# A change to a kernel

A Trainium2 kernel in Tile. Each change is traced through the code before it is run; then its result is given, and at the end why.

## The inputs

From the reference program:

~~~python
D_MODEL = 1024
BATCH = 1
SEQ = 256
DEPTH = 1
D_MIX = D_MODEL
D_SSM = D_MIX // 2
D_ATTN = D_MIX - D_SSM
SSM_GROUP = 16
N_SSM_GROUPS = D_SSM // SSM_GROUP
SSM_STATE = 64
DT_MIN = 1e-3
DT_MAX = 1e-1
HEAD_DIM = 64
N_HEADS = D_ATTN // HEAD_DIM
MOBA_BLOCK = 256
MOBA_TOPK = 3
Q_CHUNK = 16
D_FF = -(-8 * D_MODEL // (3 * 256)) * 256
RMS_EPS = 1e-6
kernel_name = "hybrid_s5_moba_block"
_first_inputs = setup_inputs
_narrow_inputs = setup_inputs
~~~

The reference program's inputs, by name, type and shape:

~~~text
x: float32 [1, 256, 1024]
g_pre_mix: float32 [1, 1024]
w_in: float32 [1, 1024, 2048]
ssm_a_re: float32 [1, 32, 64]
ssm_a_im: float32 [1, 32, 64]
ssm_log_dt: float32 [1, 32]
ssm_b_re: float32 [1, 32, 64, 16]
ssm_b_im: float32 [1, 32, 64, 16]
ssm_c_re: float32 [1, 32, 16, 64]
ssm_c_im: float32 [1, 32, 16, 64]
ssm_d: float32 [1, 32, 16]
w_glu: float32 [1, 512, 512]
b_glu: float32 [1, 512]
g_ssm_out: float32 [1, 512]
g_attn_out: float32 [1, 512]
w_out: float32 [1, 1024, 1024]
g_post_mix: float32 [1, 1024]
g_pre_ffn: float32 [1, 1024]
w_gate: float32 [1, 1024, 2816]
w_up: float32 [1, 1024, 2816]
w_down: float32 [1, 2816, 1024]
g_post_ffn: float32 [1, 1024]
~~~

## The kernel

This version passes the check below. Parts that the changes do not touch are left out, as marked.

~~~python
import math
from contextlib import ExitStack
import concourse.bass as bass
import concourse.tile as tile
from concourse import mybir
from concourse.masks import make_identity
from concourse._compat import with_exitstack
F32 = mybir.dt.float32
F32R = mybir.dt.float32r
I32 = mybir.dt.int32
AF = mybir.ActivationFunctionType
ALU = mybir.AluOpType
AX = mybir.AxisListType
P = 128
D = 1024
DH = 512
S = 256
NT = 2
NK = D // P
NH = 8
HD = 64
DFF = 2816
NG = DFF // 256
GP = 16
T4 = 4
NC = S // T4
EPS = 1e-6
RND = 12582912.0
NEG = -1.0e30
def _f32_parts(v, bits):
    parts = []
    for b in bits:
        e = math.floor(math.log2(abs(v))) + 1
        q = 2.0 ** (b - e)
        p = math.floor(v * q) / q
        parts.append(p)
        v -= p
    return parts + [v]
TWO_PI = _f32_parts(2.0 * math.pi, (11, 11))
TWO_PI[2] = 2.0 * math.pi - TWO_PI[0] - TWO_PI[1]
LN2 = [0.693145751953125, math.log(2.0) - 0.693145751953125]
@with_exitstack
def hybrid_layer_kernel(
    ctx: ExitStack,
    tc: tile.TileContext,
# ... lines 46 to 48 left out
    dbg=lambda name, ap: None,
):
    nc = tc.nc
    const = ctx.enter_context(tc.tile_pool(name="const", bufs=1))
    ring = ctx.enter_context(tc.tile_pool(name="ring", bufs=1))
    act = ctx.enter_context(tc.tile_pool(name="act", bufs=1))
    work = ctx.enter_context(tc.tile_pool(name="work", bufs=2))
    small = ctx.enter_context(tc.tile_pool(name="small", bufs=2))
    mixer = ExitStack()
    ssm = mixer.enter_context(tc.tile_pool(name="ssm", bufs=1))
    ps_a = ctx.enter_context(tc.tile_pool(name="ps_a", bufs=4, space=bass.MemoryType.PSUM))
    ps_w = ctx.enter_context(tc.tile_pool(name="ps_w", bufs=4, space=bass.MemoryType.PSUM))
    def bank(pool, name):
        return pool.tile([P, 512], F32, name=name, tag="b")
# ... lines 63 to 76 left out
        gs = slice(256 * g, 256 * (g + 1))
# ... lines 78 to 80 left out
    class Weights:
        def __init__(self, ahead):
            self.ahead, self.ready, self.made = ahead, {}, 0
        def make(self, n):
            while self.made < min(n, len(pieces)):
                src, nk = pieces[self.made]
                halves = []
                for h in range(2):
                    ks = slice(h * nk // 2, (h + 1) * nk // 2)
                    v = dict(k=nk // 2)
                    raw = ring.tile([P, 1024], F32, name="raw", tag="raw", bufs=3)
                    hi = ring.tile([P, 1024], F32R, name="w_hi", tag="w_hi", bufs=5)
                    lo = ring.tile([P, 1024], F32R, name="w_lo", tag="w_lo", bufs=5)
                    nc.sync.dma_start(out=raw.rearrange("p (k n) -> p k n", **v), in_=src[:, ks])
                    nc.scalar.copy(out=hi, in_=raw)
                    nc.vector.tensor_tensor(out=lo, in0=raw, in1=hi.bitcast(F32), op=ALU.subtract)
                    halves.append((hi.rearrange("p (k n) -> p k n", **v), lo.rearrange("p (k n) -> p k n", **v)))
                self.ready[self.made] = halves
                self.made += 1
        def get(self, i):
            self.make(i + 1 + self.ahead)
            per = []
            for hi, lo in self.ready.pop(i):
                per += [(hi[:, k], lo[:, k]) for k in range(hi.shape[1])]
            return per
    W = Weights(2)
    def split_out(hi, lo, src):
        nc.scalar.copy(out=hi, in_=src)
        nc.vector.tensor_tensor(out=lo, in0=src, in1=hi.bitcast(F32), op=ALU.subtract)
    def mm3(acc, lhs, rhs, start, stop):
        (ah, al), (bh, bl) = lhs, rhs
        nc.tensor.matmul(out=acc, lhsT=ah, rhs=bh, start=start, stop=False)
        nc.tensor.matmul(out=acc, lhsT=ah, rhs=bl, start=False, stop=False)
        nc.tensor.matmul(out=acc, lhsT=al, rhs=bh, start=False, stop=stop)
    x_v = x[0].rearrange("(t c j) d -> t j c d", t=NT, j=T4)
    out_v = out[0].rearrange("(t c j) d -> t j c d", t=NT, j=T4)
    x_sb = [act.tile([P, D], F32, name=f"x{t}") for t in range(NT)]
    for t in range(NT):
        for j in range(T4):
            (nc.sync if j % 2 == 0 else nc.scalar).dma_start(out=x_sb[t][32 * j:32 * j + 32, :], in_=x_v[t, j])
    par_a = ssm.tile([32, P], F32, name="par_a")
    par_b = ssm.tile([32, P], F32, name="par_b")
    gains = const.tile([32, P], F32, name="gains")
    ldt = ssm.tile([GP, 2], F32, name="ldt")
    nc.gpsimd.memset(gains, 0.0)
    pair = "(gp g) p -> gp (g p)"
    nc.gpsimd.dma_start(out=gains[0:8, :], in_=g_pre_mix[0].rearrange("(k p) -> k p", p=P))
    nc.gpsimd.dma_start(out=gains[8:12, :], in_=g_ssm_out[0].rearrange("(k p) -> k p", p=P))
    nc.gpsimd.dma_start(out=gains[12:16, :], in_=g_attn_out[0].rearrange("(k p) -> k p", p=P))
    nc.gpsimd.dma_start(out=par_a[0:GP, :], in_=ssm_a_re[0].rearrange(pair, g=2))
    nc.gpsimd.dma_start(out=par_a[GP:32, :], in_=ssm_a_im[0].rearrange(pair, g=2))
    nc.gpsimd.dma_start(out=ldt, in_=ssm_log_dt[0].rearrange("(gp g) -> gp g", g=2))
    for j in range(T4):
        nc.gpsimd.dma_start(out=par_b[GP:32, 32 * j:32 * j + 32], in_=ssm_d[0].rearrange(pair, g=2))
    b_nat = ssm.tile([32, 2048], F32, name="b_nat", tag="k8", bufs=4)
    c_nat = ssm.tile([32, 2048], F32, name="c_nat", tag="k8", bufs=4)
    trip = "(gp g) a b -> gp (g a b)"
    nc.gpsimd.dma_start(out=b_nat[0:GP, :], in_=ssm_b_re[0].rearrange(trip, g=2))
    nc.gpsimd.dma_start(out=b_nat[GP:32, :], in_=ssm_b_im[0].rearrange(trip, g=2))
    for row, c in ((0, ssm_c_re), (GP, ssm_c_im)):
        for g in range(2):
            nc.gpsimd.dma_start(out=c_nat[row:row + GP].rearrange("r (h g p) -> r g h p", h=16, g=2)[:, g],
                                in_=c[0].rearrange("(gp g) h p -> g gp h p", g=2)[g])
    ident = const.tile([P, P], F32, name="ident")
    make_identity(nc, ident)
    W.make(2)
    mask = const.tile([P, 2 * P], F32, name="mask")
    nc.gpsimd.memset(mask, 0.0)
    for j in range(T4):
        m = mask[32 * j:32 * j + 32, P:]
        nc.gpsimd.affine_select(out=m, in_=m, pattern=[[-1, T4], [-T4, 32]], compare_op=ALU.is_ge, fill=NEG,
                                base=j, channel_multiplier=T4)
    b_glu_sb = const.tile([P, DH], F32, name="b_glu_sb")
    nc.gpsimd.dma_start(out=b_glu_sb, in_=b_glu.broadcast_to([P, DH]))
    def rsqrt_mean(ssq, n, tag):
        v = small.tile([P, 1], F32, name="rs_v", tag=tag + "v")
        y = small.tile([P, 1], F32, name="rs_y", tag=tag + "y")
        q = small.tile([P, 1], F32, name="rs_q", tag=tag + "q")
        nc.vector.tensor_scalar(out=v, in0=ssq, scalar1=1.0 / n, scalar2=EPS, op0=ALU.mult, op1=ALU.add)
        nc.vector.tensor_scalar(out=y.bitcast(I32), in0=v.bitcast(I32), scalar1=1, scalar2=None,
                                op0=ALU.arith_shift_right)
        nc.vector.tensor_scalar(out=y.bitcast(I32), in0=y.bitcast(I32), scalar1=-1, scalar2=0x5F3759DF,
                                op0=ALU.mult, op1=ALU.add)
        for _ in range(3):
            nc.vector.tensor_tensor(out=q, in0=y, in1=y, op=ALU.mult)
            nc.vector.scalar_tensor_tensor(out=q, in0=q, scalar=-0.5, in1=v, op0=ALU.mult, op1=ALU.mult)
            nc.vector.scalar_tensor_tensor(out=y, in0=q, scalar=1.5, in1=y, op0=ALU.add, op1=ALU.mult)
        return y
    def transposed(src, t, dst_hi, dst_lo, nkt, gain=None):
        for k0 in range(0, nkt, 4):
            n = min(4, nkt - k0)
            tp = bank(ps_w, "tp")
            for i in range(n):
                nc.tensor.transpose(out=tp[:, 128 * i:128 * (i + 1)],
                                    in_=src[:, 128 * (k0 + i):128 * (k0 + i + 1)], identity=ident)
            if gain is None:
                v = tp[:, :128 * n].rearrange("p (k t) -> p k t", k=n)
                split_out(dst_hi[:, k0:k0 + n, 128 * t:128 * (t + 1)], dst_lo[:, k0:k0 + n, 128 * t:128 * (t + 1)], v)
            else:
                for i in range(n):
                    g = gain[:, k0 + i:k0 + i + 1]
                    hi = dst_hi[:, k0 + i, 128 * t:128 * (t + 1)]
                    lo = dst_lo[:, k0 + i, 128 * t:128 * (t + 1)]
                    v = tp[:, 128 * i:128 * (i + 1)]
                    nc.scalar.activation(out=hi, in_=v, func=AF.Copy, scale=g)
                    nc.vector.scalar_tensor_tensor(out=lo, in0=v, scalar=g, in1=hi.bitcast(F32),
                                                   op0=ALU.mult, op1=ALU.subtract)
    def sumsq(src, tag, n):
        s = small.tile([P, 1], F32, name="ssq", tag=tag)
        junk = ssm.tile([P, D], F32, name="junk", tag="k4", bufs=8)
        nc.scalar.activation(out=junk[:, :n], in_=src, func=AF.Square, accum_out=s)
        return s
    gt = bank(ps_w, "gt")
    nc.tensor.transpose(out=gt[:, 64:96], in_=gains, identity=ident[0:32, 0:32])
    nc.vector.tensor_copy(out=par_b[0:GP, :].rearrange("g (a p) -> g a p", a=2),
                          in_=ldt.unsqueeze(2).broadcast_to([GP, 2, 64]))
    nc.tensor.transpose(out=gt[:, 0:32], in_=par_a, identity=ident[0:32, 0:32])
    nc.tensor.transpose(out=gt[:, 32:64], in_=par_b, identity=ident[0:32, 0:32])
    par = const.tile([P, 96], F32, name="par")
    nc.vector.tensor_copy(out=par, in_=gt[:, 0:96])
    a_re, a_im, l_dt, d_sk = (par[:, 16 * i:16 * (i + 1)] for i in range(4))
    gain_pre, gain_ssm, gain_att = par[:, 64:72], par[:, 72:76], par[:, 76:80]
    dbg("par", par)
    xt_hi = act.tile([P, NK, S], F32R, name="xt_hi", tag="xt_hi")
    xt_lo = act.tile([P, NK, S], F32R, name="xt_lo", tag="xt_lo")
    for t in range(NT):
        r = rsqrt_mean(sumsq(x_sb[t], "ss0", D), D, "r0")
        xs = ssm.tile([P, D], F32, name="xs", tag="k4", bufs=8)
        nc.vector.tensor_scalar(out=xs, in0=x_sb[t], scalar1=r, scalar2=None, op0=ALU.mult)
        transposed(xs, t, xt_hi, xt_lo, NK, gain_pre)
    dbg("xt_hi", xt_hi.bitcast(F32)); dbg("xt_lo", xt_lo.bitcast(F32))
    def xs_pair(k, t):
        s = slice(128 * t, 128 * (t + 1))
        return xt_hi[:, k, s], xt_lo[:, k, s]
    def sm(name):
        return ssm.tile([P, GP], F32, name=name)
    def tt(out, a, b, op, eng=None):
        (eng or nc.vector).tensor_tensor(out=out, in0=a, in1=b, op=op)
    def stt(out, a, s, b, op0, op1):
        nc.vector.scalar_tensor_tensor(out=out, in0=a, scalar=s, in1=b, op0=op0, op1=op1)
    def ts(out, a, s1, s2, op0, op1):
        nc.vector.tensor_scalar(out=out, in0=a, scalar1=s1, scalar2=s2, op0=op0, op1=op1)
    half_pi = const.tile([P, 1], F32, name="half_pi")
    nc.vector.memset(half_pi, math.pi / 2)
    def exp_exact(out, src, n):
        a, k, r = sm(n + "a"), sm(n + "k"), sm(n + "r")
        ki = ssm.tile([P, GP], I32, name=n + "i")
# ... lines 228 to 255 left out
    lam_r = ssm.tile([P, T4, GP], F32, name="lam_r")
    lam_i = ssm.tile([P, T4, GP], F32, name="lam_i")
    tt(lam_r[:, 0], mag, cos_a, ALU.mult)
    tt(lam_i[:, 0], mag, sin_a, ALU.mult)
    def cmul(zr, zi, ar, ai, br, bi):
        tt(tmp, ar, br, ALU.mult)
        tt(tmp2, ai, bi, ALU.mult)
        tt(zr, tmp, tmp2, ALU.subtract)
        tt(tmp, ar, bi, ALU.mult)
        tt(tmp2, ai, br, ALU.mult)
        tt(zi, tmp, tmp2, ALU.add)
    for k, (i, j) in ((1, (0, 0)), (2, (1, 0)), (3, (1, 1))):
        cmul(lam_r[:, k], lam_i[:, k], lam_r[:, i], lam_i[:, i], lam_r[:, j], lam_i[:, j])
    lam_rn = ssm.tile([P, T4, GP], F32, name="lam_rn")
    lam_in = ssm.tile([P, T4, GP], F32, name="lam_in")
    ts(lam_rn, lam_r, -1.0, None, ALU.mult, ALU.bypass)
    ts(lam_in, lam_i, -1.0, None, ALU.mult, ALU.bypass)
    cf_r = ssm.tile([P, T4, GP], F32, name="cf_r")
    cf_i = ssm.tile([P, T4, GP], F32, name="cf_i")
# ... lines 275 to 284 left out
    tt(c_r, tmp, den, ALU.mult)
    tt(tmp, lam_i[:, 0], a_re, ALU.mult)
    tt(tmp2, nr, a_im, ALU.mult)
    tt(tmp, tmp, tmp2, ALU.subtract)
    tt(c_i, tmp, den, ALU.mult)
    for k in range(3):
        cmul(cf_r[:, 2 - k], cf_i[:, 2 - k], lam_r[:, k], lam_i[:, k], c_r, c_i)
    mag4 = sm("mag4")
    tt(mag4, mag, mag, ALU.mult)
    tt(mag4, mag4, mag4, ALU.mult)
    decay = ssm.tile([P, GP, NC], F32, name="decay")
    nc.gpsimd.tensor_copy(out=decay, in_=mag4.unsqueeze(2).broadcast_to([P, GP, NC]))
    nc.gpsimd.memset(decay[:, :, 0:1], 0.0)
    fr, fh = sm("fr"), sm("fh")
    ts(fr, red, 0.5 / math.pi, None, ALU.mult, ALU.bypass)
    ts(fh, fr, 3072.0, 3072.0, ALU.add, ALU.subtract)
    tt(fr, fr, fh, ALU.subtract)
    c4i = ssm.tile([P, NC], I32, name="c4i")
    c4 = ssm.tile([P, NC], F32, name="c4")
    nc.gpsimd.iota(c4i, pattern=[[T4, NC]], base=0, channel_multiplier=0)
    nc.vector.tensor_copy(out=c4, in_=c4i)
    pha = ssm.tile([P, GP, NC], F32, name="pha", tag="k4", bufs=8)
    phb = ssm.tile([P, GP, NC], F32, name="phb", tag="k4", bufs=8)
    phc = ssm.tile([P, GP, NC], F32, name="phc", tag="k4", bufs=8)
    c4b = c4.unsqueeze(1).broadcast_to([P, GP, NC])
    tt(pha, c4b, fh.unsqueeze(2).broadcast_to([P, GP, NC]), ALU.mult, nc.gpsimd)
    tt(phb, c4b, fr.unsqueeze(2).broadcast_to([P, GP, NC]), ALU.mult, nc.gpsimd)
    tt(phc, pha, phb, ALU.add, nc.gpsimd)
    ts(phc, phc, RND, RND, ALU.add, ALU.subtract)
    tt(pha, pha, phc, ALU.subtract)
    tt(pha, pha, phb, ALU.add)
    rot_c = ssm.tile([P, GP, NC], F32, name="rot_c")
    rot_s = ssm.tile([P, GP, NC], F32, name="rot_s")
    nc.scalar.activation(out=rot_s, in_=pha, func=AF.Sin, scale=2.0 * math.pi * (1.0 - 1e-7))
    nc.scalar.activation(out=phb, in_=pha, func=AF.Abs)
    nc.scalar.activation(out=rot_c, in_=phb, func=AF.Sin, scale=-2.0 * math.pi, bias=half_pi)
    b_ps, c_ps = bank(ps_w, "b_ps"), bank(ps_w, "c_ps")
    for h in range(16):
        nc.tensor.transpose(out=b_ps[:, 32 * h:32 * h + 32],
                            in_=b_nat.rearrange("r (q h) -> r h q", h=16)[:, h, :], identity=ident[0:32, 0:32])
    for h in range(16):
        nc.tensor.transpose(out=c_ps[:, 32 * h:32 * h + 32],
                            in_=c_nat[:, 128 * h:128 * (h + 1)], identity=ident[0:32, 0:32])
    b_sb = work.tile([P, 2, GP, 16], F32, name="b_sb", tag="k2", bufs=5)
    c_sb = work.tile([P, 2, GP, 16], F32, name="c_sb", tag="k2", bufs=5)
    nc.scalar.copy(out=b_sb, in_=b_ps.rearrange("p (h r g) -> p r g h", h=16, r=2))
    nc.scalar.copy(out=c_sb, in_=c_ps.rearrange("p (h r g) -> p r g h", h=16, r=2))
    bp_r = ssm.tile([P, GP, T4, 2, 16], F32, name="bp_r", tag="k8", bufs=4)
    bp_i = ssm.tile([P, GP, T4, 2, 16], F32, name="bp_i", tag="k8", bufs=4)
    cm_r = ssm.tile([P, GP, T4 + 1, 2, 16], F32, name="cm_r")
    cm_i = ssm.tile([P, GP, T4 + 1, 2, 16], F32, name="cm_i")
    for tl in (bp_r, bp_i, cm_r, cm_i):
        nc.gpsimd.memset(tl, 0.0)
    def expand(eng, m, wr, wi, zr, zi, op_r, op_i, t1, t2):
        shp = [P, T4, GP, 16]
        wide = lambda w: w.unsqueeze(3).broadcast_to(shp)
        mat = lambda n: m[:, n].unsqueeze(1).broadcast_to(shp)
        for (n1, w1), (n2, w2), z, op in (((0, wr), (1, wi), zr, op_r), ((0, wi), (1, wr), zi, op_i)):
            tt(t1, mat(n1), wide(w1), ALU.mult, eng)
            tt(t2, mat(n2), wide(w2), ALU.mult, eng)
            for g in range(2):
                hs = slice(64 * g, 64 * (g + 1))
                tt(z[hs, :, :, g, :].rearrange("p g j h -> p j g h"), t1[hs], t2[hs], op, eng)
    big = [P, T4, GP, 16]
    vt1 = ssm.tile(big, F32, name="vt1", tag="k4", bufs=8)
    vt2 = ssm.tile(big, F32, name="vt2", tag="k4", bufs=8)
    pt1 = ssm.tile(big, F32, name="pt1", tag="k4", bufs=8)
    pt2 = ssm.tile(big, F32, name="pt2", tag="k4", bufs=8)
# ... lines 353 to 356 left out
        nc.scalar.copy(out=cm_r[hs, :, 0, g, :], in_=c_sb[hs, 0])
        nc.scalar.mul(out=cm_i[hs, :, 0, g, :], in_=c_sb[hs, 1], mul=-1.0)
    dbg("bp_r", bp_r); dbg("cm_r", cm_r); dbg("cm_i", cm_i); dbg("rot_c", rot_c); dbg("rot_s", rot_s)
    bm_r = ssm.tile([P, GP, P], F32, name="bm_r", tag="k8", bufs=4)
    bm_i = ssm.tile([P, GP, P], F32, name="bm_i", tag="k8", bufs=4)
    for src, dst in ((bp_r, bm_r), (bp_i, bm_i)):
        for q in range(4):
            tp = bank(ps_w, "tp")
            for i in range(4):
                nc.tensor.transpose(out=tp[:, 128 * i:128 * (i + 1)],
                                    in_=src[:, 4 * q + i].rearrange("p j g h -> p (j g h)"), identity=ident)
            nc.scalar.copy(out=dst[:, 4 * q:4 * q + 4], in_=tp.rearrange("p (g q) -> p g q", g=4))
    toep = ssm.tile([P, GP, T4, 32], F32, name="toep")
    nc.gpsimd.memset(toep, 0.0)
    diag = ssm.tile([32, 4, 32], F32, name="diag")
    for q in range(4):
        kp = bank(ps_w, "kp")
        kv = kp[0:32].rearrange("a (g i h) -> a g i h", g=4, i=T4)
        for i in range(4):
            gp = 4 * q + i
            o = kp[0:32, 128 * i:128 * (i + 1)]
            for n, (b, c) in enumerate(((bp_r, cm_r), (bp_i, cm_i))):
                nc.tensor.matmul(out=o, lhsT=b[:, gp, 3].rearrange("p g h -> p (g h)"),
                                 rhs=c[:, gp, 0:4].rearrange("p k g h -> p (k g h)"),
                                 start=(i == 0 and n == 0), stop=(i == 3 and n == 1))
        tt(diag, ident[0:32, 0:32].unsqueeze(1).broadcast_to([32, 4, 32]),
           d_sk[0:32, 4 * q:4 * q + 4].unsqueeze(2).broadcast_to([32, 4, 32]), ALU.mult, nc.gpsimd)
        tt(kv[:, :, 0], kv[:, :, 0], diag, ALU.add)
        for j in range(T4):
            o = toep[32 * j:32 * j + 32, 4 * q:4 * q + 4, j:T4, :]
            if j % 2 == 0:
                nc.scalar.copy(out=o, in_=kv[:, :, 0:T4 - j])
            else:
                nc.vector.tensor_copy(out=o, in_=kv[:, :, 0:T4 - j])
    dbg("toep", toep); dbg("bm_r", bm_r); dbg("bm_i", bm_i)
    u_ps = [bank(ps_a, "u_ps") for _ in range(NT)]
    for hk in range(2):
        w = W.get(hk)
        for t in range(NT):
            for i in range(4):
                k = 4 * hk + i
                mm3(u_ps[t], xs_pair(k, t), w[i], k == 0, k == NK - 1)
    u_t = ssm.tile([P, NT, GP, 32], F32, name="u_t")
    for t in range(NT):
        nc.vector.transpose(out=u_t[:, t].rearrange("p g c -> p (g c)"), in_=u_ps[t])
    dbg("u_t", u_t)
    z_act = ssm.tile([P, NT, GP, 32], F32, name="z_act", tag="k4", bufs=8)
    HG = GP // 2
    k4 = lambda n: ssm.tile([P, GP, NC], F32, name=n, tag="k4", bufs=8)
    yr, yi, t1, t2, t3, t4 = (k4(n) for n in ("yr", "yi", "t1", "t2", "t3", "t4"))
    pv = lambda t: t.rearrange("p (g c) -> p g c", c=NC)
    fl = lambda t: t.rearrange("p g c -> p (g c)")
    for hf in range(2):
        gs = slice(HG * hf, HG * (hf + 1))
        s_r, s_i = bank(ps_w, "s_r"), bank(ps_w, "s_i")
        for i in range(HG):
            gp = HG * hf + i
            for sp, bm in ((s_r, bm_r), (s_i, bm_i)):
                nc.tensor.matmul(out=sp[:, NC * i:NC * (i + 1)], lhsT=bm[:, gp], rhs=u_t[:, :, gp, :],
# ... lines 416 to 423 left out
        for y in (yr, yi):
            nc.vector.tensor_tensor_scan(out=fl(y[:, gs]), data0=fl(decay[:, gs]), data1=fl(y[:, gs]), initial=0.0,
                                         op0=ALU.mult, op1=ALU.add)
        tt(t1[:, gs], yr[:, gs], rc, ALU.mult)
        tt(t2[:, gs], yi[:, gs], rs, ALU.mult)
        tt(t3[:, gs], yr[:, gs], rs, ALU.mult, nc.gpsimd)
        tt(t4[:, gs], yi[:, gs], rc, ALU.mult, nc.gpsimd)
        tt(t1[:, gs], t1[:, gs], t2[:, gs], ALU.subtract)
        tt(t3[:, gs], t3[:, gs], t4[:, gs], ALU.add, nc.gpsimd)
        yp = bank(ps_w, "yp")
        for i in range(HG):
            gp = HG * hf + i
            o = yp[:, NC * i:NC * (i + 1)]
            nc.tensor.matmul(out=o, lhsT=toep[:, gp].rearrange("p i h -> p (i h)"), rhs=u_t[:, :, gp, :],
                             start=(i == 0), stop=False)
            for n, (cm, xx) in enumerate(((cm_r, t1), (cm_i, t3))):
                nc.tensor.matmul(out=o[:, 1:], lhsT=cm[:, gp, 1:].rearrange("p k g h -> p (k g h)"),
                                 rhs=xx[:, gp, 0:NC - 1], start=False, stop=(i == HG - 1 and n == 1))
        nc.scalar.activation(out=z_act[:, :, gs, :].rearrange("p t g c -> p g t c"),
                             in_=yp.rearrange("p (g t c) -> p g t c", g=HG, t=NT), func=AF.Gelu_apprx_tanh)
    y_sb = [work.tile([P, DH], F32, name=f"y{t}", tag="k2", bufs=5) for t in range(NT)]
    for t in range(NT):
        nc.vector.transpose(out=y_sb[t], in_=z_act[:, t].rearrange("p g c -> p (g c)"))
        dbg(f"y{t}", y_sb[t])
    qk = ssm.tile([P, 2, 4, S], F32, name="qk", tag="k8", bufs=4)
    for sec in range(2):
        acc = [bank(ps_a, "qk_ps") for _ in range(2)]
# ... lines 451 to 458 left out
        for i in range(2):
# ... lines 460 to 462 left out
            else:
                nc.scalar.copy(out=qk[:, sec, 2 * i:2 * i + 2], in_=v)
    v_ps = [bank(ps_a, "v_ps") for _ in range(NT)]
    for hk in range(2):
        w = W.get(6 + hk)
        for t in range(NT):
            for i in range(4):
                k = 4 * hk + i
                mm3(v_ps[t], xs_pair(k, t), w[i], k == 0, k == NK - 1)
    v_sb = ssm.tile([P, NT, NH, HD], F32, name="v_sb", tag="k4", bufs=8)
    for t in range(NT):
        nc.scalar.copy(out=v_sb[:, t], in_=v_ps[t].rearrange("p (h d) -> p h d", h=NH))
    mix_hi = ssm.tile([P, NK, S], F32R, name="mix_hi", tag="k8", bufs=4)
    mix_lo = ssm.tile([P, NK, S], F32R, name="mix_lo", tag="k8", bufs=4)
    def into_mix(y, t, k0, gain, ssq_n, scale, tag):
        r = rsqrt_mean(sumsq(y, "ss" + tag, DH), ssq_n, "r" + tag)
        ys = work.tile([P, DH], F32, name="ys", tag="k2", bufs=5)
        nc.vector.tensor_scalar(out=ys, in0=y, scalar1=r, scalar2=scale, op0=ALU.mult, op1=ALU.mult)
        transposed(ys, t, mix_hi[:, k0:k0 + 4], mix_lo[:, k0:k0 + 4], 4, gain)
    for t in range(NT):
        nk = P * (t + 1)
        per = 512 // nk
        sc = ssm.tile([P, NH, nk], F32, name="sc", tag="k4" if t == 0 else "k8", bufs=8 if t == 0 else 4)
        mx = small.tile([P, NH], F32, name="mx")
        sm_ = small.tile([P, NH], F32, name="sum")
        for h0 in range(0, NH, 2 * per):
            sp = [bank(ps_w, "sp") for _ in range(2)]
            for i in range(2 * per):
                h = h0 + i
                rows = slice(HD * (h % 2), HD * (h % 2 + 1))
                nc.tensor.matmul(out=sp[h % 2][:, nk * (i // 2):nk * (i // 2 + 1)],
# ... lines 494 to 501 left out
        for h in range(NH):
            nc.scalar.activation(out=sc[:, h], in_=sc[:, h], func=AF.Exp, scale=HD ** -0.5,
                                 bias=mx[:, h:h + 1], accum_out=sm_[:, h:h + 1])
        pt = ssm.tile([P, NH, t + 1, P], F32, name="pt", tag="k4" if t == 0 else "k8", bufs=8 if t == 0 else 4)
        for h0 in range(0, NH, per):
            tp = bank(ps_w, "tp")
            for i in range(4):
                h, kt = h0 + i // (t + 1), i % (t + 1)
                nc.tensor.transpose(out=tp[:, P * i:P * (i + 1)], in_=sc[:, h, P * kt:P * (kt + 1)], identity=ident)
            dst = pt[:, h0:h0 + per].rearrange("p h k q -> p (h k q)")
            (nc.scalar.copy if (h0 // per) % 2 else nc.vector.tensor_copy)(out=dst, in_=tp)
        av = bank(ps_w, "av")
        for h in range(NH):
            for kt in range(t + 1):
                nc.tensor.matmul(out=av[:, HD * h:HD * (h + 1)], lhsT=pt[:, h, kt], rhs=v_sb[:, kt, h],
                                 start=(h == 0 and kt == 0), stop=(h == NH - 1 and kt == t))
        nc.vector.reciprocal(out=sm_, in_=sm_)
        at = work.tile([P, NH, HD], F32, name="at", tag="k2", bufs=5)
        tt(at, av.rearrange("p (h d) -> p h d", h=NH), sm_.unsqueeze(2).broadcast_to([P, NH, HD]), ALU.mult)
        dbg(f"at{t}", at)
        into_mix(at.rearrange("p h d -> p (h d)"), t, 4, gain_att, DH, 1.0, "a")
    yt_hi = ssm.tile([P, 4, S], F32R, name="yt_hi", tag="k4", bufs=8)
    yt_lo = ssm.tile([P, 4, S], F32R, name="yt_lo", tag="k4", bufs=8)
# ... lines 525 to 527 left out
    for t in range(NT):
        zp = bank(ps_w, "zp")
        for k in range(4):
            ts_ = slice(P * t, P * (t + 1))
            mm3(zp, (yt_hi[:, k, ts_], yt_lo[:, k, ts_]), w[k], k == 0, k == 3)
        zs = work.tile([P, DH], F32, name="zs", tag="k2", bufs=5)
        tt(zs, zp, b_glu_sb, ALU.add)
        nc.scalar.activation(out=zs, in_=zs, func=AF.Tanh, scale=0.5)
        stt(zs, zs, 1.0, y_sb[t], ALU.add, ALU.mult)
        into_mix(zs, t, 0, gain_ssm, 4.0 * DH, 0.5, "s")
    dbg("mix_hi", mix_hi.bitcast(F32)); dbg("mix_lo", mix_lo.bitcast(F32))
    g_rows = ssm.tile([P, 2, D], F32, name="g_rows", tag="k8", bufs=4)
    g_mix_sb, g_ffn_sb = g_rows[:, 0], g_rows[:, 1]
    nc.gpsimd.dma_start(out=g_mix_sb, in_=g_post_mix.broadcast_to([P, D]))
    nc.gpsimd.dma_start(out=g_ffn_sb, in_=g_pre_ffn.broadcast_to([P, D]))
    acc = [[bank(ps_a, "o_ps") for _ in range(2)] for _ in range(NT)]
    for half in (0, 1):
        w = W.get(9 + 2 * half) + W.get(10 + 2 * half)
        for t in range(NT):
            for i in range(4):
                k = 4 * (1 - half) + i
                ts_ = slice(P * t, P * (t + 1))
                for n in range(2):
                    wn = tuple(p[:, 512 * n:512 * (n + 1)] for p in w[i])
                    mm3(acc[t][n], (mix_hi[:, k, ts_], mix_lo[:, k, ts_]), wn,
                        half == 0 and i == 0, half == 1 and i == 3)
    def residual(t, gain, tag):
        s2 = small.tile([P, 2], F32, name="s2", tag="s2" + tag)
        for n in range(2):
            junk = work.tile([P, 512], F32, name="junk2", tag="k2", bufs=5)
            nc.scalar.activation(out=junk, in_=acc[t][n], func=AF.Square, accum_out=s2[:, n:n + 1])
        nc.vector.tensor_tensor(out=s2[:, 0:1], in0=s2[:, 0:1], in1=s2[:, 1:2], op=ALU.add)
        r = rsqrt_mean(s2[:, 0:1], D, "r" + tag)
        for n in range(2):
            ns = slice(512 * n, 512 * (n + 1))
            m = work.tile([P, 512], F32, name="m", tag="k2", bufs=5)
            nc.vector.scalar_tensor_tensor(out=m, in0=acc[t][n], scalar=r, in1=gain[:, ns], op0=ALU.mult, op1=ALU.mult)
            nc.vector.tensor_tensor(out=x_sb[t][:, ns], in0=x_sb[t][:, ns], in1=m, op=ALU.add)
    xt_hi = act.tile([P, NK, S], F32R, name="xt_hi", tag="xt_hi")
    xt_lo = act.tile([P, NK, S], F32R, name="xt_lo", tag="xt_lo")
    for t in range(NT):
        residual(t, g_mix_sb, "m")
        r = rsqrt_mean(sumsq(x_sb[t], "ss1", D), D, "r1")
        xs = ssm.tile([P, D], F32, name="xs", tag="k4", bufs=8)
        nc.vector.scalar_tensor_tensor(out=xs, in0=x_sb[t], scalar=r, in1=g_ffn_sb, op0=ALU.mult, op1=ALU.mult)
        transposed(xs, t, xt_hi, xt_lo, NK)
    dbg("x1", x_sb[0]); dbg("h2", xt_hi.bitcast(F32))
    mixer.close()
    ffn = ctx.enter_context(tc.tile_pool(name="ffn", bufs=1))
    g_out_sb = ffn.tile([P, D], F32, name="g_out_sb")
    nc.scalar.dma_start(out=g_out_sb, in_=g_post_ffn.broadcast_to([P, D]))
    acc = [[bank(ps_a, "f_ps") for _ in range(2)] for _ in range(NT)]
    late = []
    def down():
        fh, fl, w, first, last = late.pop(0)
        for t in range(NT):
            ts_ = slice(P * t, P * (t + 1))
            for n in range(2):
                wn = tuple(p[:, 512 * n:512 * (n + 1)] for p in w)
                mm3(acc[t][n], (fh[:, ts_], fl[:, ts_]), wn, first, last)
    for g in range(NG):
        wg, wu, wd = W.get(13 + 3 * g), W.get(14 + 3 * g), W.get(15 + 3 * g)
        for b in range(2):
# ... lines 591 to 596 left out
            f = ffn.tile([P, S], F32, name="f", bufs=2)
            fh = ffn.tile([P, S], F32R, name="fh", tag="fh", bufs=3)
            fl = ffn.tile([P, S], F32R, name="fl", tag="fl", bufs=3)
# ... lines 600 to 610 left out
_INS = ['x', 'g_pre_mix', 'w_in', 'ssm_a_re', 'ssm_a_im', 'ssm_log_dt', 'ssm_b_re', 'ssm_b_im',
        'ssm_c_re', 'ssm_c_im', 'ssm_d', 'w_glu', 'b_glu', 'g_ssm_out', 'g_attn_out', 'w_out',
        'g_post_mix', 'g_pre_ffn', 'w_gate', 'w_up', 'w_down', 'g_post_ffn']
def kernel(**inputs):
# ... lines 615 to 621 left out
    for name in _INS:
        a = _np.ascontiguousarray(inputs[name])
        arrays[f"in_{name}_dram"] = a
        args.append(nc.dram_tensor(f"in_{name}_dram", a.shape, _mybir.dt.from_np(a.dtype), kind="ExternalInput").ap())
    args.append(nc.dram_tensor("out_0_dram", (1, S, D), F32, kind="ExternalOutput").ap())
# ... lines 627 to 631 left out
~~~

## The check

Each version is built for the chip and then run in the instruction-level simulator with its race detector on. The run must end, and the outputs must be finite and agree with the reference within bounds. A version can fail by a data race, a semaphore race, a deadlock, NaN or inf, wrong values, a read of memory that it has not written, or a refusal by the build. The simulator fills memory that was never written with NaN and refuses most reads of bytes that still belong to an earlier tile. Tile gives a tile its slot at its first write; tiles of one tag take their slots in the order in which the code first writes them, while other ready work may be reordered; a deadlock over slots is found when the kernel is built.

## Change 1, to the kernel above

~~~diff
--- before.py
+++ after.py
@@ -115,35 +115,36 @@
     x_v = x[0].rearrange("(t c j) d -> t j c d", t=NT, j=T4)
     out_v = out[0].rearrange("(t c j) d -> t j c d", t=NT, j=T4)
     x_sb = [act.tile([P, D], F32, name=f"x{t}") for t in range(NT)]
-    for t in range(NT):
-        for j in range(T4):
-            (nc.sync if j % 2 == 0 else nc.scalar).dma_start(out=x_sb[t][32 * j:32 * j + 32, :], in_=x_v[t, j])
     par_a = ssm.tile([32, P], F32, name="par_a")
     par_b = ssm.tile([32, P], F32, name="par_b")
-    gains = const.tile([32, P], F32, name="gains")
+    gains = ssm.tile([32, P], F32, name="gains")
+    gains2 = ssm.tile([32, P], F32, name="gains2")
     ldt = ssm.tile([GP, 2], F32, name="ldt")
-    nc.gpsimd.memset(gains, 0.0)
-    pair = "(gp g) p -> gp (g p)"
-    nc.gpsimd.dma_start(out=gains[0:8, :], in_=g_pre_mix[0].rearrange("(k p) -> k p", p=P))
-    nc.gpsimd.dma_start(out=gains[8:12, :], in_=g_ssm_out[0].rearrange("(k p) -> k p", p=P))
-    nc.gpsimd.dma_start(out=gains[12:16, :], in_=g_attn_out[0].rearrange("(k p) -> k p", p=P))
-    nc.gpsimd.dma_start(out=par_a[0:GP, :], in_=ssm_a_re[0].rearrange(pair, g=2))
-    nc.gpsimd.dma_start(out=par_a[GP:32, :], in_=ssm_a_im[0].rearrange(pair, g=2))
-    nc.gpsimd.dma_start(out=ldt, in_=ssm_log_dt[0].rearrange("(gp g) -> gp g", g=2))
-    for j in range(T4):
-        nc.gpsimd.dma_start(out=par_b[GP:32, 32 * j:32 * j + 32], in_=ssm_d[0].rearrange(pair, g=2))
     b_nat = ssm.tile([32, 2048], F32, name="b_nat", tag="k8", bufs=4)
     c_nat = ssm.tile([32, 2048], F32, name="c_nat", tag="k8", bufs=4)
+    pair = "(gp g) p -> gp (g p)"
     trip = "(gp g) a b -> gp (g a b)"
-    nc.gpsimd.dma_start(out=b_nat[0:GP, :], in_=ssm_b_re[0].rearrange(trip, g=2))
-    nc.gpsimd.dma_start(out=b_nat[GP:32, :], in_=ssm_b_im[0].rearrange(trip, g=2))
-    for row, c in ((0, ssm_c_re), (GP, ssm_c_im)):
-        for g in range(2):
-            nc.gpsimd.dma_start(out=c_nat[row:row + GP].rearrange("r (h g p) -> r g h p", h=16, g=2)[:, g],
-                                in_=c[0].rearrange("(gp g) h p -> g gp h p", g=2)[g])
+    nc.vector.memset(gains, 0.0)
+    nc.vector.memset(gains2, 0.0)
+    nc.sync.dma_start(out=x_sb[0], in_=x_v[0])
+    nc.scalar.dma_start(out=gains[0:8, :], in_=g_pre_mix[0].rearrange("(k p) -> k p", p=P))
+    nc.scalar.dma_start(out=par_a[0:GP, :], in_=ssm_a_re[0].rearrange(pair, g=2))
+    nc.scalar.dma_start(out=par_a[GP:32, :], in_=ssm_a_im[0].rearrange(pair, g=2))
+    nc.scalar.dma_start(out=ldt, in_=ssm_log_dt[0].rearrange("(gp g) -> gp g", g=2))
+    nc.scalar.dma_start(out=par_b[GP:32, :],
+                        in_=ssm_d[0].rearrange(pair, g=2).unsqueeze(1).broadcast_to([GP, T4, 32]))
+    nc.sync.dma_start(out=x_sb[1], in_=x_v[1])
+    for row, m in ((0, ssm_b_re), (GP, ssm_b_im)):
+        nc.scalar.dma_start(out=b_nat[row:row + GP], in_=m[0].rearrange(trip, g=2))
     ident = const.tile([P, P], F32, name="ident")
     make_identity(nc, ident)
     W.make(2)
+    for row, m in ((0, ssm_c_re), (GP, ssm_c_im)):
+        for g in range(2):
+            nc.scalar.dma_start(out=c_nat[row:row + GP].rearrange("r (h g p) -> r g h p", h=16, g=2)[:, g],
+                                in_=m[0].rearrange("(gp g) h p -> g gp h p", g=2)[g])
+    nc.scalar.dma_start(out=gains2[0:4, :], in_=g_ssm_out[0].rearrange("(k p) -> k p", p=P))
+    nc.scalar.dma_start(out=gains2[4:8, :], in_=g_attn_out[0].rearrange("(k p) -> k p", p=P))
     mask = const.tile([P, 2 * P], F32, name="mask")
     nc.gpsimd.memset(mask, 0.0)
     for j in range(T4):
@@ -151,7 +152,8 @@
         nc.gpsimd.affine_select(out=m, in_=m, pattern=[[-1, T4], [-T4, 32]], compare_op=ALU.is_ge, fill=NEG,
                                 base=j, channel_multiplier=T4)
     b_glu_sb = const.tile([P, DH], F32, name="b_glu_sb")
-    nc.gpsimd.dma_start(out=b_glu_sb, in_=b_glu.broadcast_to([P, DH]))
+    nc.scalar.dma_start(out=b_glu_sb, in_=b_glu.broadcast_to([P, DH]))
+    RS = -1.0 / 8192.0
     def rsqrt_mean(ssq, n, tag):
         v = small.tile([P, 1], F32, name="rs_v", tag=tag + "v")
         y = small.tile([P, 1], F32, name="rs_y", tag=tag + "y")
@@ -161,18 +163,24 @@
                                 op0=ALU.arith_shift_right)
         nc.vector.tensor_scalar(out=y.bitcast(I32), in0=y.bitcast(I32), scalar1=-1, scalar2=0x5F3759DF,
                                 op0=ALU.mult, op1=ALU.add)
-        for _ in range(3):
-            nc.vector.tensor_tensor(out=q, in0=y, in1=y, op=ALU.mult)
-            nc.vector.scalar_tensor_tensor(out=q, in0=q, scalar=-0.5, in1=v, op0=ALU.mult, op1=ALU.mult)
-            nc.vector.scalar_tensor_tensor(out=y, in0=q, scalar=1.5, in1=y, op0=ALU.add, op1=ALU.mult)
+        for c in (3.0, 12.0, 768.0):
+            nc.vector.scalar_tensor_tensor(out=q, in0=y, scalar=v, in1=y, op0=ALU.mult, op1=ALU.mult)
+            nc.vector.scalar_tensor_tensor(out=y, in0=q, scalar=-c, in1=y, op0=ALU.add, op1=ALU.mult)
         return y
-    def transposed(src, t, dst_hi, dst_lo, nkt, gain=None):
+    def diagonal(r, scale, tag):
+        d = small.tile([P, P], F32, name="dg", tag="dg")
+        nc.vector.tensor_scalar(out=d, in0=ident, scalar1=r, scalar2=scale, op0=ALU.mult, op1=ALU.mult)
+        return d
+    def transposed(src, t, dst_hi, dst_lo, nkt, gain=None, diag=None):
         for k0 in range(0, nkt, 4):
             n = min(4, nkt - k0)
             tp = bank(ps_w, "tp")
             for i in range(n):
-                nc.tensor.transpose(out=tp[:, 128 * i:128 * (i + 1)],
-                                    in_=src[:, 128 * (k0 + i):128 * (k0 + i + 1)], identity=ident)
+                o, a = tp[:, 128 * i:128 * (i + 1)], src[:, 128 * (k0 + i):128 * (k0 + i + 1)]
+                if diag is None:
+                    nc.tensor.transpose(out=o, in_=a, identity=ident)
+                else:
+                    nc.tensor.matmul(out=o, lhsT=a, rhs=diag, start=(i == 0), stop=(i == n - 1))
             if gain is None:
                 v = tp[:, :128 * n].rearrange("p (k t) -> p k t", k=n)
                 split_out(dst_hi[:, k0:k0 + n, 128 * t:128 * (t + 1)], dst_lo[:, k0:k0 + n, 128 * t:128 * (t + 1)], v)
@@ -190,24 +198,23 @@
         junk = ssm.tile([P, D], F32, name="junk", tag="k4", bufs=8)
         nc.scalar.activation(out=junk[:, :n], in_=src, func=AF.Square, accum_out=s)
         return s
+    par = const.tile([P, 80], F32, name="par")
+    a_re, a_im, l_dt, d_sk = (par[:, 16 * i:16 * (i + 1)] for i in range(4))
+    gain_pre, gain_ssm, gain_att = par[:, 64:72], par[:, 72:76], par[:, 76:80]
     gt = bank(ps_w, "gt")
-    nc.tensor.transpose(out=gt[:, 64:96], in_=gains, identity=ident[0:32, 0:32])
+    nc.tensor.transpose(out=gt[:, 0:32], in_=gains, identity=ident[0:32, 0:32])
+    nc.vector.tensor_copy(out=gain_pre, in_=gt[:, 0:8])
     nc.vector.tensor_copy(out=par_b[0:GP, :].rearrange("g (a p) -> g a p", a=2),
                           in_=ldt.unsqueeze(2).broadcast_to([GP, 2, 64]))
+    gt = bank(ps_w, "gt")
     nc.tensor.transpose(out=gt[:, 0:32], in_=par_a, identity=ident[0:32, 0:32])
     nc.tensor.transpose(out=gt[:, 32:64], in_=par_b, identity=ident[0:32, 0:32])
-    par = const.tile([P, 96], F32, name="par")
-    nc.vector.tensor_copy(out=par, in_=gt[:, 0:96])
-    a_re, a_im, l_dt, d_sk = (par[:, 16 * i:16 * (i + 1)] for i in range(4))
-    gain_pre, gain_ssm, gain_att = par[:, 64:72], par[:, 72:76], par[:, 76:80]
-    dbg("par", par)
+    nc.vector.tensor_copy(out=par[:, 0:64], in_=gt[:, 0:64])
     xt_hi = act.tile([P, NK, S], F32R, name="xt_hi", tag="xt_hi")
     xt_lo = act.tile([P, NK, S], F32R, name="xt_lo", tag="xt_lo")
     for t in range(NT):
         r = rsqrt_mean(sumsq(x_sb[t], "ss0", D), D, "r0")
-        xs = ssm.tile([P, D], F32, name="xs", tag="k4", bufs=8)
-        nc.vector.tensor_scalar(out=xs, in0=x_sb[t], scalar1=r, scalar2=None, op0=ALU.mult)
-        transposed(xs, t, xt_hi, xt_lo, NK, gain_pre)
+        transposed(x_sb[t], t, xt_hi, xt_lo, NK, gain_pre, diagonal(r, RS, "0"))
     dbg("xt_hi", xt_hi.bitcast(F32)); dbg("xt_lo", xt_lo.bitcast(F32))
     def xs_pair(k, t):
         s = slice(128 * t, 128 * (t + 1))
@@ -293,7 +300,7 @@
     tt(mag4, mag, mag, ALU.mult)
     tt(mag4, mag4, mag4, ALU.mult)
     decay = ssm.tile([P, GP, NC], F32, name="decay")
-    nc.gpsimd.tensor_copy(out=decay, in_=mag4.unsqueeze(2).broadcast_to([P, GP, NC]))
+    nc.scalar.copy(out=decay, in_=mag4.unsqueeze(2).broadcast_to([P, GP, NC]))
     nc.gpsimd.memset(decay[:, :, 0:1], 0.0)
     fr, fh = sm("fr"), sm("fh")
     ts(fr, red, 0.5 / math.pi, None, ALU.mult, ALU.bypass)
@@ -310,9 +317,9 @@
     tt(pha, c4b, fh.unsqueeze(2).broadcast_to([P, GP, NC]), ALU.mult, nc.gpsimd)
     tt(phb, c4b, fr.unsqueeze(2).broadcast_to([P, GP, NC]), ALU.mult, nc.gpsimd)
     tt(phc, pha, phb, ALU.add, nc.gpsimd)
-    ts(phc, phc, RND, RND, ALU.add, ALU.subtract)
-    tt(pha, pha, phc, ALU.subtract)
-    tt(pha, pha, phb, ALU.add)
+    nc.gpsimd.tensor_scalar(out=phc, in0=phc, scalar1=RND, scalar2=RND, op0=ALU.add, op1=ALU.subtract)
+    tt(pha, pha, phc, ALU.subtract, nc.gpsimd)
+    tt(pha, pha, phb, ALU.add, nc.gpsimd)
     rot_c = ssm.tile([P, GP, NC], F32, name="rot_c")
     rot_s = ssm.tile([P, GP, NC], F32, name="rot_s")
     nc.scalar.activation(out=rot_s, in_=pha, func=AF.Sin, scale=2.0 * math.pi * (1.0 - 1e-7))
@@ -367,11 +374,10 @@
                                     in_=src[:, 4 * q + i].rearrange("p j g h -> p (j g h)"), identity=ident)
             nc.scalar.copy(out=dst[:, 4 * q:4 * q + 4], in_=tp.rearrange("p (g q) -> p g q", g=4))
     toep = ssm.tile([P, GP, T4, 32], F32, name="toep")
-    nc.gpsimd.memset(toep, 0.0)
-    diag = ssm.tile([32, 4, 32], F32, name="diag")
+    nc.gpsimd.memset(toep[32:64], 0.0)
+    nc.gpsimd.memset(toep[64:P], 0.0)
     for q in range(4):
         kp = bank(ps_w, "kp")
-        kv = kp[0:32].rearrange("a (g i h) -> a g i h", g=4, i=T4)
         for i in range(4):
             gp = 4 * q + i
             o = kp[0:32, 128 * i:128 * (i + 1)]
@@ -379,15 +385,9 @@
                 nc.tensor.matmul(out=o, lhsT=b[:, gp, 3].rearrange("p g h -> p (g h)"),
                                  rhs=c[:, gp, 0:4].rearrange("p k g h -> p (k g h)"),
                                  start=(i == 0 and n == 0), stop=(i == 3 and n == 1))
-        tt(diag, ident[0:32, 0:32].unsqueeze(1).broadcast_to([32, 4, 32]),
-           d_sk[0:32, 4 * q:4 * q + 4].unsqueeze(2).broadcast_to([32, 4, 32]), ALU.mult, nc.gpsimd)
-        tt(kv[:, :, 0], kv[:, :, 0], diag, ALU.add)
-        for j in range(T4):
-            o = toep[32 * j:32 * j + 32, 4 * q:4 * q + 4, j:T4, :]
-            if j % 2 == 0:
-                nc.scalar.copy(out=o, in_=kv[:, :, 0:T4 - j])
-            else:
-                nc.vector.tensor_copy(out=o, in_=kv[:, :, 0:T4 - j])
+        nc.scalar.copy(out=toep[0:32, 4 * q:4 * q + 4], in_=kp[0:32].rearrange("a (g i h) -> a g i h", g=4, i=T4))
+    for j in range(1, T4):
+        nc.scalar.dma_start(out=toep[32 * j:32 * j + 32, :, j:T4, :], in_=toep[0:32, :, 0:T4 - j, :])
     dbg("toep", toep); dbg("bm_r", bm_r); dbg("bm_i", bm_i)
     u_ps = [bank(ps_a, "u_ps") for _ in range(NT)]
     for hk in range(2):
@@ -400,6 +400,9 @@
     for t in range(NT):
         nc.vector.transpose(out=u_t[:, t].rearrange("p g c -> p (g c)"), in_=u_ps[t])
     dbg("u_t", u_t)
+    du = ssm.tile([P, NT, GP, 32], F32, name="du", tag="k4", bufs=8)
+    for t in range(NT):
+        tt(du[:, t], u_t[:, t], d_sk.unsqueeze(2).broadcast_to([P, GP, 32]), ALU.mult, nc.gpsimd)
     z_act = ssm.tile([P, NT, GP, 32], F32, name="z_act", tag="k4", bufs=8)
     HG = GP // 2
     k4 = lambda n: ssm.tile([P, GP, NC], F32, name=n, tag="k4", bufs=8)
@@ -431,11 +434,13 @@
         tt(t1[:, gs], t1[:, gs], t2[:, gs], ALU.subtract)
         tt(t3[:, gs], t3[:, gs], t4[:, gs], ALU.add, nc.gpsimd)
         yp = bank(ps_w, "yp")
+        nc.tensor.matmul(out=yp, lhsT=ident, rhs=du[:, :, gs, :].rearrange("p t g c -> p g t c"),
+                         start=True, stop=False)
         for i in range(HG):
             gp = HG * hf + i
             o = yp[:, NC * i:NC * (i + 1)]
             nc.tensor.matmul(out=o, lhsT=toep[:, gp].rearrange("p i h -> p (i h)"), rhs=u_t[:, :, gp, :],
-                             start=(i == 0), stop=False)
+                             start=False, stop=False)
             for n, (cm, xx) in enumerate(((cm_r, t1), (cm_i, t3))):
                 nc.tensor.matmul(out=o[:, 1:], lhsT=cm[:, gp, 1:].rearrange("p k g h -> p (k g h)"),
                                  rhs=xx[:, gp, 0:NC - 1], start=False, stop=(i == HG - 1 and n == 1))
@@ -472,13 +477,14 @@
     v_sb = ssm.tile([P, NT, NH, HD], F32, name="v_sb", tag="k4", bufs=8)
     for t in range(NT):
         nc.scalar.copy(out=v_sb[:, t], in_=v_ps[t].rearrange("p (h d) -> p h d", h=NH))
+    gt = bank(ps_w, "gt")
+    nc.tensor.transpose(out=gt[:, 0:32], in_=gains2, identity=ident[0:32, 0:32])
+    nc.vector.tensor_copy(out=par[:, 72:80], in_=gt[:, 0:8])
     mix_hi = ssm.tile([P, NK, S], F32R, name="mix_hi", tag="k8", bufs=4)
     mix_lo = ssm.tile([P, NK, S], F32R, name="mix_lo", tag="k8", bufs=4)
     def into_mix(y, t, k0, gain, ssq_n, scale, tag):
         r = rsqrt_mean(sumsq(y, "ss" + tag, DH), ssq_n, "r" + tag)
-        ys = work.tile([P, DH], F32, name="ys", tag="k2", bufs=5)
-        nc.vector.tensor_scalar(out=ys, in0=y, scalar1=r, scalar2=scale, op0=ALU.mult, op1=ALU.mult)
-        transposed(ys, t, mix_hi[:, k0:k0 + 4], mix_lo[:, k0:k0 + 4], 4, gain)
+        transposed(y, t, mix_hi[:, k0:k0 + 4], mix_lo[:, k0:k0 + 4], 4, gain, diagonal(r, scale * RS, tag))
     for t in range(NT):
         nk = P * (t + 1)
         per = 512 // nk
@@ -509,7 +515,7 @@
                 h, kt = h0 + i // (t + 1), i % (t + 1)
                 nc.tensor.transpose(out=tp[:, P * i:P * (i + 1)], in_=sc[:, h, P * kt:P * (kt + 1)], identity=ident)
             dst = pt[:, h0:h0 + per].rearrange("p h k q -> p (h k q)")
-            (nc.scalar.copy if (h0 // per) % 2 else nc.vector.tensor_copy)(out=dst, in_=tp)
+            nc.scalar.copy(out=dst, in_=tp)
         av = bank(ps_w, "av")
         for h in range(NH):
             for kt in range(t + 1):
@@ -538,26 +544,29 @@
     dbg("mix_hi", mix_hi.bitcast(F32)); dbg("mix_lo", mix_lo.bitcast(F32))
     g_rows = ssm.tile([P, 2, D], F32, name="g_rows", tag="k8", bufs=4)
     g_mix_sb, g_ffn_sb = g_rows[:, 0], g_rows[:, 1]
-    nc.gpsimd.dma_start(out=g_mix_sb, in_=g_post_mix.broadcast_to([P, D]))
-    nc.gpsimd.dma_start(out=g_ffn_sb, in_=g_pre_ffn.broadcast_to([P, D]))
+    nc.scalar.dma_start(out=g_mix_sb, in_=g_post_mix.broadcast_to([P, D]))
+    nc.scalar.dma_start(out=g_ffn_sb, in_=g_pre_ffn.broadcast_to([P, D]))
     acc = [[bank(ps_a, "o_ps") for _ in range(2)] for _ in range(NT)]
     for half in (0, 1):
         w = W.get(9 + 2 * half) + W.get(10 + 2 * half)
         for t in range(NT):
-            for i in range(4):
-                k = 4 * (1 - half) + i
-                ts_ = slice(P * t, P * (t + 1))
-                for n in range(2):
+            ts_ = slice(P * t, P * (t + 1))
+            for n in range(2):
+                for i in range(4):
+                    k = 4 * (1 - half) + i
                     wn = tuple(p[:, 512 * n:512 * (n + 1)] for p in w[i])
                     mm3(acc[t][n], (mix_hi[:, k, ts_], mix_lo[:, k, ts_]), wn,
                         half == 0 and i == 0, half == 1 and i == 3)
-    def residual(t, gain, tag):
+    def sumsq2(halves, tag):
         s2 = small.tile([P, 2], F32, name="s2", tag="s2" + tag)
         for n in range(2):
             junk = work.tile([P, 512], F32, name="junk2", tag="k2", bufs=5)
-            nc.scalar.activation(out=junk, in_=acc[t][n], func=AF.Square, accum_out=s2[:, n:n + 1])
+            nc.scalar.activation(out=junk, in_=halves[n], func=AF.Square, accum_out=s2[:, n:n + 1])
         nc.vector.tensor_tensor(out=s2[:, 0:1], in0=s2[:, 0:1], in1=s2[:, 1:2], op=ALU.add)
-        r = rsqrt_mean(s2[:, 0:1], D, "r" + tag)
+        return s2[:, 0:1]
+    def residual(t, gain, tag):
+        r = rsqrt_mean(sumsq2(acc[t], tag), D, "r" + tag)
+        nc.vector.tensor_scalar(out=r, in0=r, scalar1=RS, scalar2=None, op0=ALU.mult)
         for n in range(2):
             ns = slice(512 * n, 512 * (n + 1))
             m = work.tile([P, 512], F32, name="m", tag="k2", bufs=5)
@@ -566,11 +575,16 @@
     xt_hi = act.tile([P, NK, S], F32R, name="xt_hi", tag="xt_hi")
     xt_lo = act.tile([P, NK, S], F32R, name="xt_lo", tag="xt_lo")
     for t in range(NT):
-        residual(t, g_mix_sb, "m")
-        r = rsqrt_mean(sumsq(x_sb[t], "ss1", D), D, "r1")
-        xs = ssm.tile([P, D], F32, name="xs", tag="k4", bufs=8)
-        nc.vector.scalar_tensor_tensor(out=xs, in0=x_sb[t], scalar=r, in1=g_ffn_sb, op0=ALU.mult, op1=ALU.mult)
-        transposed(xs, t, xt_hi, xt_lo, NK)
+        with tc.high_priority(2500):
+            residual(t, g_mix_sb, "m")
+            xg = ssm.tile([P, D], F32, name="xg", tag="k4", bufs=8)
+            xh = [x_sb[t][:, 512 * n:512 * (n + 1)] for n in range(2)]
+            ssq = sumsq2(xh, "x")
+            for n in range(2):
+                ns = slice(512 * n, 512 * (n + 1))
+                nc.vector.tensor_tensor(out=xg[:, ns], in0=xh[n], in1=g_ffn_sb[:, ns], op=ALU.mult)
+            r = rsqrt_mean(ssq, D, "r1")
+            transposed(xg, t, xt_hi, xt_lo, NK, None, diagonal(r, RS, "1"))
     dbg("x1", x_sb[0]); dbg("h2", xt_hi.bitcast(F32))
     mixer.close()
     ffn = ctx.enter_context(tc.tile_pool(name="ffn", bufs=1))
~~~

### Trace

1. Hunks in order.
   - Loads: `x_sb` by one DMA per t; `gains`/`gains2` in `ssm`; parameter, `b_nat`, `c_nat` and `b_glu_sb` loads on ACT.
   - `rsqrt_mean`: scaled Newton steps, constant `RS`.
   - `diagonal` (tag `dg`); `transposed` gains a matmul form.
   - `par` is 80 wide, filled in three pieces through `gt` banks.
   - `decay` copy on ACT; phase rounding on GpSimd.
   - `toep`: partial memset, one ACT copy per q, three SBUF DMAs; skip term moved to `du` (tag `k4`) and an identity matmul into `yp`.
   - `into_mix` without `ys`; `pt` copies all on ACT.
   - Output projection loop reordered; `sumsq2`, `residual`, `xg`, `high_priority`.

2. `x_sb[0]` is [128, 1024]; `x_v[0]` is [4, 32, 1024] (j, c, d). Both hold 131072 elements. Walked in order, row 32j+c takes x_v[0, j, c], exactly the old four-piece mapping. The `par_b` load is [16, 128] against [16, 4, 32]: column 32j+q takes d[gp, q], the old result. Would a dimensionality difference be refused? The Trainium skill does not say. Data flow is right, and dim 0 on each SBUF side is the partition; a small build risk remains.

3. Small parameters. `gains` is zeroed over 32 rows, rows 0:8 loaded, and the transpose gives [128, 32], of which columns 0:8 go to `par[:, 64:72]`. `par_a` rows 0:32 are fully loaded. `par_b` rows 0:16 come from `ldt`, 16:32 from the DMA; both precede the second `gt`. `par[:, 0:64]` gets a_re, a_im, l_dt, d_sk. `gains2` rows 0:4 are SSM, 4:8 attention; columns 0:8 land in `par[:, 72:80]`, so 72:76 SSM and 76:80 attention. Its copy stands after `v_sb` and before the first `into_mix`. Every slice has a writer before its reader.

4. Does the Newton rewrite keep its value? True step: y' = -0.5·y(v·y² - 3). First trip, c=3: the stored value is -2·y1. Second, c=12: v·4·y1² - 12 = 4(v·y1² - 3), times -2·y1, is 16·y2. Third, c=768: 256(v·y2² - 3)·16·y2 = -8192·y3. `RS` = -1/8192 restores y3 exactly, a power of two. Users: first norm passes `RS`, `into_mix` passes `scale * RS`, `residual` multiplies r, the second norm passes `RS`. The final norm's lines are left out; `residual` keeps its signature and now scales internally, so a call to it stays right.

5. Matmul form of `transposed`: lhsT = x block [128 tokens, 128 features], rhs = diag [128, 128], both F32. The output [feature, token n] is x[n, feature]·r[n]·scale. Inputs are finite, so the zero terms add nothing. Four column-disjoint groups share a bank, `start` only at i=0. Are i=1..3 accumulating on stale data? The first clears bits for the whole bank over all four quadrants, so the next three find theirs clear and overwrite. Correct.

6. `into_mix` now reads `y` directly; the 0.5 for `zs` survives as `scale * RS`. Slots of `k2` (5): b_sb, c_sb, y0, y1, at0; at1 reuses one of b/c, zs0 the other, zs1 takes y0's after `stt` of zs0. Nothing earlier needs zs1, so no cycle.

7. Phase on GpSimd: `phc`, `pha`, `phb` are SBUF fp32. Adding and subtracting RND rounds in fp32 as before. `decay` on ACT reads a broadcast `mag4`; the memset of column 0 follows as a tracked write. Legal operands.

8. `toep`. The memsets cover 32:64 and 64:128. For q=0..3 the ACT copy fills rows 0:32, four groups each, all i. The DMA at j=1 writes rows 32:64, i=1..3 from i=0..2; j=2 writes 64:96, i=2..3 from 0..1; j=3 writes 96:128, i=3 from 0. These are the former contents less the skip term, and the uncovered lower blocks are zeros. Source and destination partitions do not overlap, and each side steps partitions only in dim 0. Tile's dependencies order copies before DMAs, memset before DMA, DMA before the `yp` matmul.

9. Skip term. Previously d[gp] on the (g h) diagonal for i=j, times u. Now `du[p, t, gp, c] = u_t·d_sk[p, gp]`, with d repeated for each j in column 32j+q, hence partition 32j+gh of `d_sk`. The identity matmul streams 8·2·32 = 512 columns ordered g, t, c. `o = yp[:, 64*i:...]` with rhs `u_t[:, :, gp, :]` is also t, c. The columns agree. It starts the whole bank and sets every bit; the following start=False matmuls add. The operand is [P, 8, 2, 32], one bank of output.

10. `k4` slots (8). Before `du`: two junks, pha, phb, phc, vt1, vt2, pt1, pt2, all finishing independently. Then du, yr, yi, t1..t4 are seven, z_act the eighth, all live during half 0. Could it be a ninth? `v_sb` is first written later, after the halves release du and the temporaries. Part of the loop is left out, but the printed k4 tiles fit exactly. `xg` later meets few live tiles.

11. `k8` slots (4): b_nat, c_nat, bp_r, bp_i; bm_r and bm_i take the first two; qk takes one of bp. mix_hi, mix_lo, sc(t=1), then pt(t=1) takes qk's after the scores. g_rows takes sc's after its transposes. The ACT queue's DMA wait is on PE work whose ACT inputs are earlier. No cycle shows.

12. Output projection: for each (t, n), half 0 i=0 starts and half 1 i=3 stops; eight k's each, now contiguous per half. The W.get order is unchanged. `sumsq2` sums two 512 halves. xg = x·g_ffn then diag(r) equals x·r·g. `high_priority` alters choice among ready work, and first-write order per tag stays.

13. Space, bytes per partition: ring 53248, act 24576, work 10240, const 3936, k8 32768, k4 32768, cm 20480, toep 8192, rot 8192, decay 4096, u_t 4096, c4 pair 512, four 512-byte tiles 2048, ldt 32, lam and cf 1536, `dg` 1024. Sum 207744, against about 208 KiB: about 5,100 left. The `sm` tiles are 64 bytes each, perhaps 30 to 40 with hidden ones (about 2500), and the scalar-sized `small` tiles about 1300. It fits, though the total is not fully visible. Growth over the passing version: +512 `gains2`, +1024 `dg`, -512 `diag`, -64 `par`, about 1 KiB.

14. Weighing: no printed line yields a race, wrong value or unwritten read. The remaining risks are build matters: DMA shapes of different rank and tight SBUF. The riskiest new access is the identity matmul over `du` feeding `yp`, closed by its g, t, c order and `start=True` over the full bank. The forecast is a pass.

Verdict before the run: it passes the check (chance of passing: 80 in 100).

### Result

The version passed the check.

## Why change 1 passed

A near version read memory that it had not written, or went out of bounds:

~~~text
RuntimeError: Attempt to read data for sbuf tensor par_150 (id: 30) accessed memory that's uninitialized
~~~

From that version to this one:

~~~diff
--- before.py
+++ after.py
@@ -211,5 +211,4 @@
     nc.tensor.transpose(out=gt[:, 32:64], in_=par_b, identity=ident[0:32, 0:32])
     nc.vector.tensor_copy(out=par[:, 0:64], in_=gt[:, 0:64])
-    dbg("par", par)
     xt_hi = act.tile([P, NK, S], F32R, name="xt_hi", tag="xt_hi")
     xt_lo = act.tile([P, NK, S], F32R, name="xt_lo", tag="xt_lo")
@@ -479,4 +478,7 @@
     for t in range(NT):
         nc.scalar.copy(out=v_sb[:, t], in_=v_ps[t].rearrange("p (h d) -> p h d", h=NH))
+    gt = bank(ps_w, "gt")
+    nc.tensor.transpose(out=gt[:, 0:32], in_=gains2, identity=ident[0:32, 0:32])
+    nc.vector.tensor_copy(out=par[:, 72:80], in_=gt[:, 0:8])
     mix_hi = ssm.tile([P, NK, S], F32R, name="mix_hi", tag="k8", bufs=4)
     mix_lo = ssm.tile([P, NK, S], F32R, name="mix_lo", tag="k8", bufs=4)
~~~

The easiest break was `par`, which changed from one copy, `nc.vector.tensor_copy(out=par, in_=gt[:, 0:96])`, to pieces. `par` is 80 columns wide. `gain_pre` receives 64:72 and `par[:, 0:64]` receives the parameters. Only `nc.vector.tensor_copy(out=par[:, 72:80], in_=gt[:, 0:8])` covers the rest. Those columns are `gain_ssm` (72:76) and `gain_att` (76:80). The columns come from `gains2`, zeroed over 32 rows and loaded in rows 0:4 and 4:8, through a transpose traced after `v_sb` and before the first `into_mix`.

The near version lacks that transpose and copy, and the printed lines hold no other writer of 72:80. The simulator reported uninitialized memory in `par_150`. The message does not name the reading instruction. It is likely the `scale=g` read of `gain_att` in `transposed`, called from the first `into_mix`. The removed `dbg("par", par)` covers all of `par`, but its printed default is `lambda name, ap: None`. What the left-out call passes is not visible. Removing `dbg` alone was not run.

The deciding rule is in the stated check and the message: here, every byte of `par` that is read must have been written. The scaled Newton steps, `toep` DMAs and `du` matmul also preserve their values in the code.

On a chip. No chip run of this version is shown, and a pass in the simulator leaves that open.

The trace in hindsight. The forecast was right. Step 3 decided it: it named writers for `par` columns 0:64, 64:72 and 72:80 and put the last before the first `into_mix`. One statement is doubtful, in step 6: "zs1 takes y0's after `stt` of zs0". The `at0` slot is released once its transposes and square are done, so `zs1` need not wait for `y0`; the absence of a cycle stands. Recounted and correct: -2, 16 and -8192 in step 4, eight `k4` tiles in step 10, and the sum of 207744 bytes in step 13. The result settles the doubts about DMA ranks (step 2) and space (step 13) for the build. Step 4 on the final norm and step 13 on the `sm` tiles rested on left-out lines.

To carry over. When one full copy into a shared parameter tile is split into several, list the columns each piece writes and confirm that every named slice has a writer traced before its first reader, including any debugging read of the whole tile.
